# A change to a kernel

A Trainium2 kernel in Tile for eight cores. Each change is traced through the code before it is run; then its result is given, and at the end why.

## The inputs

From the reference program:

~~~python
D_MODEL = 1024
BATCH = 1
SEQ = 256
DEPTH = 2
GRID_W = 64
CTX_LEN = 256
ROPE_THETA = 10000.0
NORM_EPS = 1e-6
NEG_INF = -1e30
Q_BLOCK = 128
HEAD_DIM = 64
A_HEADS = 8
A_KV_HEADS = 2
B_HEADS = 8
B_KV_HEADS = 2
WINDOW = 128
A_Q_W = A_HEADS * HEAD_DIM
A_KV_W = A_KV_HEADS * HEAD_DIM
B_Q_W = B_HEADS * HEAD_DIM
B_KV_W = B_KV_HEADS * HEAD_DIM
EVEN_WIDTHS = (A_Q_W, A_KV_W, A_KV_W, B_Q_W, B_KV_W, B_KV_W)
EVEN_IN_W = sum(EVEN_WIDTHS)
EVEN_OUT_W = (A_HEADS + B_HEADS) * HEAD_DIM
C_HEADS = 8
C_Q_LORA = 384
C_KV_LORA = 256
C_NOPE = 128
C_ROPE = 64
C_V = 128
C_IN_W = C_Q_LORA + C_KV_LORA + C_ROPE
PEER_HEADS = 8
PEER_KEYS = 128
PEER_EXPERTS = PEER_KEYS * PEER_KEYS
PEER_KEY_DIM = 256
PEER_TOPK = 16
PEER_BLOCK = 128
N_EVEN = (DEPTH + 1) // 2
N_ODD = DEPTH // 2
kernel_name = "hybrid_gqa_swa_mla_peer_prefix_dit"
~~~

The reference program's inputs, by name, type and shape, before any split over the cores:

~~~text
x: bfloat16 [1, 256, 1024]
c: bfloat16 [1, 1024]
ctx: bfloat16 [1, 256, 1024]
c_ctx: bfloat16 [1024]
mod_w: bfloat16 [2, 1024, 6144]
mod_b: bfloat16 [2, 6144]
mix_norm: bfloat16 [2, 1024]
ffn_norm: bfloat16 [2, 1024]
even_w_in: bfloat16 [1, 1024, 1536]
even_w_out: bfloat16 [1, 1024, 1024]
a_q_norm: bfloat16 [1, 64]
a_k_norm: bfloat16 [1, 64]
b_q_norm: bfloat16 [1, 64]
b_k_norm: bfloat16 [1, 64]
b_sink: bfloat16 [1, 8]
mla_w_in: bfloat16 [1, 1024, 704]
mla_q_a_norm: bfloat16 [1, 384]
mla_kv_a_norm: bfloat16 [1, 256]
mla_w_uq: bfloat16 [1, 384, 1536]
mla_w_ukv: bfloat16 [1, 256, 2048]
mla_q_nope_norm: bfloat16 [1, 128]
mla_q_rope_norm: bfloat16 [1, 64]
mla_k_nope_norm: bfloat16 [1, 128]
mla_k_rope_norm: bfloat16 [1, 64]
mla_w_out: bfloat16 [1, 1024, 1024]
peer_w_query: bfloat16 [2, 1024, 2048]
peer_sub_keys: bfloat16 [2, 8, 2, 128, 128]
peer_u: bfloat16 [2, 16384, 1024]
peer_v: bfloat16 [2, 16384, 1024]
~~~

## The kernel

This version passes the check below. Parts that the changes do not touch are left out, as marked.

~~~python
import numpy as np
import concourse.bass as bass
from concourse import mybir
from concourse.kernels.custom_comms.mesh import (
    tile_mesh_allgather_device,
    tile_mesh_alltoall_device,
    tile_mesh_einops_device,
    tile_mesh_reducescatter_device,
)
BF = mybir.dt.bfloat16
F16 = mybir.dt.float16
F32 = mybir.dt.float32
# ... lines 13 to 16 left out
AX = mybir.AxisListType
# ... lines 18 to 34 left out
def _rope():
# ... lines 36 to 42 left out
    S = np.repeat(s, 2, axis=1)
# ... lines 44 to 55 left out
def kernel(tc, ins, outs):
    nc = tc.nc
    V, S, P, T, G = nc.vector, nc.scalar, nc.gpsimd, nc.tensor, nc.gpsimd
    sp = nc.sync
    pid = sp.partition_id()
# ... lines 61 to 76 left out
    for qt in range(2):
# ... lines 78 to 81 left out
    d_rope = nc.inline_tensor(rope_np.reshape(256, 128), name="c_rope")
    d_ropo = nc.inline_tensor(rope_own.reshape(512, 128), name="c_ropo")
    d_pc = nc.inline_tensor(pc, name="c_pc")
# ... lines 85 to 102 left out
    ):
        def acc(shape, dt=F32):
            return pacc.tile(shape, dt, name="acc")
        def mm(shape, dt=F32):
            return pmm.tile(shape, dt, name="mm")
        def tr(shape, dt=F32):
            return ptr.tile(shape, dt, name="tr")
        def after(inst, prev):
            tc.add_manual_dep(inst.ins, prev.ins.name, mybir.DependencyInfo(mybir.DependencyClass.NoSync, mybir.DependencyReason.DATA), reason="engine order")
        class Chain:
            def __init__(self, eng):
                self._eng, self._prev = eng, None
            def __getattr__(self, nm):
                f = getattr(self._eng, nm)
                def call(*a, **kw):
                    r = f(*a, **kw)
                    if self._prev is not None:
                        after(r, self._prev)
                    self._prev = r
                    return r
                return call
        fpool = tc.sbuf_pool(name="front", bufs=1, reuse_waits="tile")
        kp = fpool.__enter__()
        eps = cp.tile([128, 1], F32, name="eps")
        V.memset(eps[:], EPS)
        warm = cp.tile([128, 1], F32, name="warm")
        S.activation(warm[:], eps[:], ACT.Exp)
        idb = cp.tile([128, 128], BF, name="idb")
        idh = cp.tile([128, 128], F16, name="idh")
        idf = cp.tile([128, 128], F32, name="idf")
        pcs = cp.tile([128, 32], F32, name="pcs")
        vecs = cp.tile([37, 128], BF, name="vecs")
        vecb = cp.tile([96, 128], BF, name="vecb")
        cc = cp.tile([128, 2], BF, name="cc")
        sp.dma_start(out=cc[:, 0:1], in_=ins["c"][0].rearrange("(p o) -> p o", o=1))
        sp.dma_start(out=cc[:, 1:2], in_=ins["c_ctx"][:].rearrange("(p o) -> p o", o=1))
        modwa = wp.tile([128, 2048], BF, name="modwa", tag="tB1")
        sp.dma_start(out=modwa[:], in_=ins["mod_w"][0, :, 0:2048])
# ... lines 141 to 151 stand in the diff
        V.tensor_scalar(e1[:], e1[:], 1.0, None, op0=ALU.add)
        V.reciprocal(e1[:], e1[:])
        V.tensor_tensor(e1[:], e1[:], cc[:], op=ALU.mult)
# ... lines 155 to 166 stand in the diff
            mg = mg[:, :, 0 : 2 * n]
            tile_mesh_allgather_device(tc, mg, ms[:].rearrange("p a b -> p (a b)"), "R p f -> S p R f", replica_groups=GROUPS)
# ... lines 169 to 175 stand in the diff
        cb = (pid // 4) * 768
        w0 = ins["even_w_in"][0]
        S_off = [(cb + (pid % 4) * 128, 0, 128), (cb + 512 + ((pid % 4) // 2) * 64, 128, 64), (cb + 640 + ((pid % 4) // 2) * 64, 192, 64)]
        V.tensor_copy(win[0:1, 0, 0:1], msa[0:1, 0, 0:1])
        for off, dst, n in S_off:
            sp.dma_start(
                out=win[:, :, dst : dst + n],
                in_=w0[:, bass.ds(off, n)].rearrange("(k p) n -> p k n", p=128),
            )
        V.tensor_copy(xs[0:1, 2, 0:1], msa[0:1, 0, 0:1])
        sp.dma_start(out=xs[:, 2:4, :], in_=ins["ctx"][0].rearrange("(t p) d -> p t d", p=128))
        modwb = wp.tile([128, 4096], BF, name="modwb", tag="tB0")
        V.tensor_copy(modwb[0:1, 0:1], msa[0:1, 0, 0:1])
# ... lines 189 to 206 stand in the diff
        ones = cp.tile([128, 1], F32, name="ones")
        V.memset(ones[:], 1.0)
        nhalf = cp.tile([128, 16], F32, name="nhalf")
        V.memset(nhalf[:], -0.5)
        def rstd(dst, ss, n, tag, prev=None):
            sh = list(ss.shape)
            t = st.tile(sh, F32, name="ln_" + tag)
            d = V.tensor_scalar(t[:], ss, 1.0 / n, EPS, op0=ALU.mult, op1=ALU.add)
            if prev is not None:
                after(d, prev)
            e = nhalf[0 : sh[0], :]
            if len(sh) == 3:
                e = e[:, 0 : sh[1] * sh[2]].rearrange("p (a b) -> p a b", a=sh[1])
            else:
                e = e[:, 0 : sh[1]]
            G.tensor_tensor(dst, t[:], e, op=ALU.pow)
        vcp = tr([128, 134], BF)
        T.transpose(vcp[:, 0:37], vecs[:], idb[0:37, 0:37])
        T.transpose(vcp[:, 38:134], vecb[:], idb[0:96, 0:96])
        vc = cp.tile([128, 37], F32, name="vc")
        V.tensor_copy(vc[:], vcp[:, 0:37])
        vb = cp.tile([128, 96], F32, name="vb")
        V.tensor_copy(vb[:], vcp[:, 38:134])
        mixn = lambda l: vc[:, 8 * l : 8 * l + 8]
        ffnn = lambda l: vc[:, 16 + 8 * l : 24 + 8 * l]
        def bc(ap, shape):
            return ap.to_broadcast(shape)
        def scaled(dst, m, g, E):
            E.tensor_scalar(dst, m, 1.0, None, op0=ALU.add)
            E.tensor_tensor(dst, dst, g.unsqueeze(2).to_broadcast([128, 8, 2]), op=ALU.mult)
        mv = [cp.tile([128, 48, 2], F32, name="mv%d" % l) for l in range(2)]
        am = [cp.tile([128, 8, 2], F32, name="am%d" % l) for l in range(2)]
        af = [cp.tile([128, 8, 2], F32, name="af%d" % l) for l in range(2)]
# ... lines 240 to 244 left out
        m0, m1 = mods_of(0), mods_of(1)
# ... lines 246 to 251 left out
        def load_u(l, gates, c0, E=None):
            raws = []
            for z, gate in enumerate(gates):
                i2 = c0 + z
                u = up.tile([128, 2, 1024], BF, name="u")
                if gate is not None:
                    (E or V).tensor_copy(u[0:1, 0, 0:1], gate)
                bulk(out=u[:], in_=ins["peer_u"][l, 256 * i2 : 256 * i2 + 256].rearrange("(i j) d -> j i d", j=128))
                raws.append(u)
            return raws
        def trans_u(u, vec, prev=None):
            ut = up.tile([128, 2, 8, 128], BF, name="u")
            for ii in range(2):
                p = tr([128, 8, 128], BF)
                for k in range(8):
                    tp = T.transpose(p[:, k, :], u[:, ii, k * 128 : (k + 1) * 128], idb[:])
                    if prev is not None and ii == 0 and k == 0:
                        after(tp, prev)
                if vec and ii:
                    V.tensor_copy(ut[:, ii], p[:])
                else:
                    S.copy(ut[:, ii], p[:])
            return ut
        def load_v(l, mg, gate=None):
            v = wp.tile([128, 16, 512], BF, name="v%d" % mg)
            if gate is not None:
                V.tensor_copy(v[0:1, 0, 0:1], gate)
            for i4 in range(2):
                bulk(out=v[:, 8 * i4 : 8 * i4 + 8, :], in_=ins["peer_v"][l, 1024 * i4 : 1024 * i4 + 1024, 512 * mg : 512 * mg + 512].rearrange("(i j) d -> j i d", j=128))
            return v
        def load_q(l):
            wq = wp.tile([128, 8, 256], BF, name="wq")
            bulk(out=wq[:], in_=ins["peer_w_query"][l].rearrange("(k p) n -> p k n", p=128))
# ... lines 285 to 296 stand in the diff
        xT = wp.tile([128, 8, 512], BF, name="xT", tag="tC")
        hT = wp.tile([128, 2, 8, 512], F16, name="hT", tag="tA")
        qacc = [acc([128, 256]) for _ in range(4)]
        def x_trans(s_, prev):
            for k4 in range(2):
                p = tr([128, 4, 256], BF)
                for kk in range(4):
                    for t in range(2):
                        k = 4 * k4 + kk
                        tp = T.transpose(p[:, kk, t * 128 : (t + 1) * 128], xs[:, 2 * s_ + t, k * 128 : (k + 1) * 128], idb[:])
                        if prev and kk == 0 and t == 0:
                            after(tp, prev[2])
                xo_ = xT[:, 4 * k4 : 4 * k4 + 4, 256 * s_ : 256 * s_ + 256]
                if k4:
                    ev = V.tensor_copy(xo_, p[:])
                else:
# ... lines 313 to 319 stand in the diff
                hi_ = S.activation(hT[:, 0, k, sl_], xT[:, k, sl_], ACT.Copy, scale=m0.am[:, k, s : s + 1])
                lo_ = V.scalar_tensor_tensor(hT[:, 1, k, sl_], xT[:, k, sl_], m0.am[:, k, s : s + 1], hT[:, 0, k, sl_], op0=ALU.mult, op1=ALU.subtract)
# ... lines 322 to 360 stand in the diff
            V.tensor_scalar(gt[:, i, :], gab[:, 2 * i, :], pcs[:, 1:2], 0.125 if i == 0 else 1.0, op0=ALU.mult, op1=ALU.mult)
            V.tensor_scalar(gg[:, i, :], gab[:, 2 * i + 1, :], pcs[:, 0:1], 0.125 if i == 0 else 1.0, op0=ALU.mult, op1=ALU.mult)
        V.tensor_tensor(gg[:], gg[:], gt[:], op=ALU.add)
        Cg = cp.tile([128, 2, 3, 64], F32, name="Cg")
        Sg = cp.tile([128, 2, 3, 64], F32, name="Sg")
        gx = cp.tile([128, 3, 64], F32, name="gx")
        for h in range(3):
            gh = gg[:, h // 2, :]
            V.tensor_copy(gx[:, h, :], gh)
            for t in range(2):
                V.tensor_tensor(Cg[:, t, h, :], rope[:, t, 0, :], gh, op=ALU.mult)
                V.tensor_tensor(Sg[:, t, h, 0::2], rope[:, t, 1, 0::2], gg[:, h // 2, 1::2], op=ALU.mult)
                V.tensor_tensor(Sg[:, t, h, 1::2], rope[:, t, 1, 1::2], gg[:, h // 2, 0::2], op=ALU.mult)
        snk = cp.tile([128, 2], F32, name="snk")
        sn16 = kp.tile([128, 2, 8], F32, name="sn16")
# ... lines 376 to 381 stand in the diff
        modw1 = wp.tile([128, 6144], BF, name="modw1", tag="tD")
        bulk(out=modw1[:], in_=ins["mod_w"][1])
        io8 = cp.tile([128, 128, 8], F16, name="io8")
# ... lines 385 to 479 stand in the diff
            for kt in range(4):
                for hl in range(2):
                    T.matmul(op[hs, 0:256], lhsT=vhl[:, hl, kt, :], rhs=pT[:, h, kt, :], start=(kt == 0 and hl == 0), stop=(kt == 3 and hl == 1))
            for kt in range(2):
                for hl in range(2):
                    T.matmul(op[hs, 256:512], lhsT=vhl[:, hl, 2 + kt, :], rhs=pT[:, h, 4 + kt, :], start=(kt == 0 and hl == 0), stop=(kt == 1 and hl == 1))
        osd = kp.tile([128, 8, 2, 64], F16, name="osd")
        opv = op[:].rearrange("p (s c t) -> p s c t", s=2, c=8)
# ... lines 488 to 512 stand in the diff
            v = lambda q: q.rearrange("p k (s t) -> p k s t", s=ns)
            bcs = lambda q: q.unsqueeze(3).to_broadcast([128, 8, ns, nt // ns])
            sqt = st.tile([128, 8, 64], F32, name="gtmp")
            sv = sqt[:, :, 0:nt]
            V.tensor_tensor(sv, x, x, op=ALU.mult)
            p = tr([64, 1])
            for k in range(8):
                T.matmul(p[0:nt, :], lhsT=sv[:, k, :], rhs=ones[:, 0:1], start=(k == 0), stop=(k == 7))
            hw = st.tile([128, 8, 64], F32, name="hw")
            hv = hw[:, :, 0:nt]
            V.tensor_tensor(v(hv), v(x), bcs(a), op=ALU.mult)
            rs = st.tile([64, 1], F32, name="rsn")
            rstd(rs[0:nt, :], p[0:nt, :], 1024, "n%d" % nt)
            rp = tr([128, 64])
            T.matmul(rp[:, 0:nt], lhsT=rs[0:nt, :].to_broadcast([nt, 128]), rhs=idf[0:nt, 0:nt], start=True, stop=True)
            V.tensor_tensor(hv, hv, rp[:, 0:nt].unsqueeze(1).to_broadcast([128, 8, nt]), op=ALU.mult)
            V.tensor_tensor(v(dst), v(hv), bcs(b), op=ALU.add)
            return hv
        def norm_low(dst, hv, hi, b, nt):
            ns = b.shape[2]
            v = lambda q: q.rearrange("p k (s t) -> p k s t", s=ns)
# ... lines 534 to 540 stand in the diff
        def peer_(kp, l, w, x, a, b, nt, hls):
            NT = 8 * nt
            ntt = nt // 16
            np_ = 2
            pw = nt // 2
            nt2 = ntt // 2
            n8 = 8 * nt
            w0 = n8
            h2s = kp.tile([128, 512], F16, name="h2s")
            h2v = h2s[:, 0:n8].rearrange("p (k t) -> p k t", k=8)
            hw = norm_mod(h2v, x, a, b, nt, "f%d" % l)
            h2a_ = wp.tile([128, 8 * 1024], F16, name="h2a", tag="tD")
            h2a = h2a_[:, 0 : 8 * w0].rearrange("p (r f) -> p r f", r=8)
            h2r = [h2a[:, :, 0:n8].rearrange("p r (k t) -> p r k t", k=8)]
            tile_mesh_allgather_device(tc, h2a, h2s[:, 0:w0], "R p f -> S p R f", replica_groups=GROUPS)
            if hls == 2:
                h2l = kp.tile([128, 512], F16, name="h2l")
                norm_low(h2l[:, 0:n8].rearrange("p (k t) -> p k t", k=8), hw, h2v, b, nt)
                h2b = h2a_[:, 8 * w0 : 8 * (w0 + n8)].rearrange("p (r f) -> p r f", r=8)
# ... lines 560 to 566 stand in the diff
                for p_ in range(2):
                    for k in range(8):
                        lastq = T.matmul(qps[p_][:, 0:NT], lhsT=w.wq[:, k, p_ * 128 : (p_ + 1) * 128], rhs=h2r[hl][:, :, k, :], start=(hl == 0 and k == 0), stop=(hl == hls - 1 and k == 7))
            for p_ in range(2):
                qo = [qT[:, z, p_, 0:NT].rearrange("p (g s q) -> p s g q", s=8, g=ntt) for z in range(2)]
                qi = qps[p_][:, 0:NT].rearrange("p (s g q) -> p s g q", s=8, g=ntt)
                S.copy(qo[0], qi)
                nc.vector.tensor_tensor(qo[1], qi, qo[0], op=ALU.subtract)
            sv = []
            for tt in range(ntt):
                if tt % nt2 == 0:
                    ps = (mm if tt == 0 else acc)([128, 2, 2, 128])
                for p_ in range(2):
                    for hl in range(2):
                        lt = qT[:, hl, p_, 128 * tt : 128 * tt + 128]
                        T.matmul(ps[:, tt % nt2, p_, :], lhsT=lt, rhs=w.kT[:, p_, :], start=(hl == 0), stop=(hl == 1))
                    sv.append(ps[:, tt % nt2, p_, :])
            V = Chain(nc.vector)
# ... lines 585 to 630 left out
                be = kp.tile([128, nt2, 16], F32, name="be")
# ... lines 632 to 656 left out
                tile_mesh_einops_device(tc, rcv[:], snd[:].rearrange("p t x k -> p (t x) k"), rearrange="R (S q) a k -> S q a R k", sizes={"S": 8}, replica_groups=GROUPS)
# ... lines 658 to 661 left out
            def spread(pt, rcv):
                ijg = kp.tile([128, 3, pw], F16, name="ijg%d" % pt)
                ps = tr([128, 3, pw], F16)
# ... lines 665 to 669 left out
            def gates(pt, ijg, pause, gpool=2):
                gs = wp.tile([128, 8, 16 * pw], F16, name="gs", tag="tB%d" % pt)
                gsv = gs[:].rearrange("p s (i t) -> p s i t", i=16)
                for g in range(pw // 8):
# ... lines 674 to 680 left out
                    for q4 in range(2):
                        ps = mm([128, 4, 128])
# ... lines 683 to 690 left out
            def experts(uord, eord, i0=0, i1=16):
                for i in range(i0, i1):
                    ps = acc([128, 512])
# ... lines 694 to 706 left out
            def down(pt, mg, vord):
# ... lines 708 to 716 left out
                for mi in range(4):
                    dst = ys[:, :, mi, pw * pt : pw * pt + pw]
                    src = pss[mi][:].rearrange("p (s t) -> p s t", s=8)
# ... lines 720 to 731 left out
            r1 = select(1, lambda: box.append(gates(0, spread(0, r0)[0], none)))
# ... lines 733 to 748 left out
            if l == 0:
                gsrc = g1[0:1, 0, 0, 0:1]
                nx_.mwin = wp.tile([128, 8, 704], BF, name="mwin", tag="tD")
                V.tensor_copy(nx_.mwin[0:1, 0, 0:1], gsrc)
                bulk(out=nx_.mwin[:], in_=ins["mla_w_in"][0].rearrange("(k p) n -> p k n", p=128))
                nx_.raw1 += load_u(1, [gsrc] * 3, 5, V)
                nx_.wuq = wp.tile([128, 3, 192], BF, name="wuq")
                bulk(out=nx_.wuq[:], in_=ins["mla_w_uq"][0].rearrange("(k p) n -> p k n", p=128))
                nx_.wukv = wp.tile([128, 2, 256], BF, name="wukv")
                bulk(out=nx_.wukv[:], in_=ins["mla_w_ukv"][0].rearrange("(k p) n -> p k n", p=128))
                nx_.w1 = K()
                nx_.w1.wq, nx_.sk1 = load_q(1)
            gate(1, g1)
            if l == 0:
                nx_.mwo = wp.tile([128, 8, 1024], BF, name="mwo", tag="tC")
                bulk(out=nx_.mwo[:], in_=ins["mla_w_out"][0].rearrange("(r p) n -> p r n", p=128))
            down(0, 1, {})
            down(1, 0, {})
            reduce(0)
# ... lines 768 to 774 stand in the diff
        y0, mw = peer(0, w0_, x1[:], m0.af, m0.sf, 64, 2)
        scaled(am[1][:], mv[1][:, 8:16, :], mixn(1), G)
        scaled(af[1][:], mv[1][:, 32:40, :], ffnn(1), G)
        mw.w1.uts = [trans_u(mw.raw1[c], True, mw.vm) for c in range(3)]
        mw.w1.v = [load_v(1, mg, y0[0:1, 4, 0:1]) for mg in range(2)]
        x2 = st.tile([128, 8, 64], F32, name="x2", tag="xst")
        gated_add(x2[:], x1[:], m0.gf, y0, 64)
        mpool = tc.sbuf_pool(name="mla", bufs=1, reuse_waits="tile")
        kp = mpool.__enter__()
        mwin, wuq, wukv, mwo, raw1, w1_ = mw.mwin, mw.wuq, mw.wukv, mw.mwo, mw.raw1, mw.w1
        w1_.kT = trans_q(mw.sk1)
        ropo = cp.tile([64, 2, 64], F32, name="ropo")
        sp.dma_start(out=ropo[:], in_=d_ropo[bass.ds(pid * 64, 64), :].rearrange("p (c n) -> p c n", c=2))
        gm_ = cp.tile([128, 384], BF, name="gmla")
        for o_, nm_, n_ in ((0, "mla_q_nope_norm", 128), (128, "mla_q_rope_norm", 64), (192, "mla_k_nope_norm", 128), (320, "mla_k_rope_norm", 64)):
            sp.dma_start(out=gm_[:, o_ : o_ + n_], in_=ins[nm_][0:1, :].to_broadcast([128, n_]))
        scl = 192.0**-0.5
        gqs = cp.tile([128, 192], F32, name="gqs")
        V.tensor_scalar(gqs[:], gm_[:, 0:192], scl, None, op0=ALU.mult)
        gks = cp.tile([128, 192], F32, name="gks")
        V.tensor_copy(gks[:], gm_[:, 192:384])
        Cq = cp.tile([128, 2, 64], F32, name="Cq")
        Sq = cp.tile([128, 2, 64], F32, name="Sq")
        gpe = gqs[:, 128:192]
        for t in range(2):
            V.tensor_tensor(Cq[:, t], rope[:, t, 0, :], gpe, op=ALU.mult)
            V.tensor_tensor(Sq[:, t, 0::2], rope[:, t, 1, 0::2], gpe[:, 1::2], op=ALU.mult)
            V.tensor_tensor(Sq[:, t, 1::2], rope[:, t, 1, 1::2], gpe[:, 0::2], op=ALU.mult)
# ... lines 803 to 807 left out
        junk = kp.tile([128, 384], BF, name="junk")
# ... lines 809 to 832 left out
        ps = tr([128, 288], F16)
# ... lines 834 to 851 left out
        for qt in range(2):
# ... lines 853 to 858 left out
        for kt in range(4):
# ... lines 860 to 869 left out
        for qt in range(2):
# ... lines 871 to 878 left out
        for kt in range(4):
# ... lines 880 to 883 left out
        ps = tr([128, 2, 256], F16)
        for qt in range(2):
# ... lines 886 to 889 left out
        ps = tr([128, 512], F16)
        for kt in range(4):
# ... lines 892 to 897 left out
        for qt in range(2):
# ... lines 899 to 905 left out
            ps = tr([128, 4, 128], F16)
# ... lines 907 to 913 left out
        for kt in range(4):
# ... lines 915 to 939 left out
        sp.dma_start(out=out[0].rearrange("(r p) d -> p r d", r=8), in_=xg[:])
~~~

## The check

Each version is built for the chip and then run in the instruction-level simulator with its race detector on. The run must end, and the outputs must be finite and agree with the reference within bounds. A version can fail by a data race, a semaphore race, a deadlock, NaN or inf, wrong values, a read of memory that it has not written, or a refusal by the build. The simulator fills memory that was never written with NaN and refuses most reads of bytes that still belong to an earlier tile. Tile gives a tile its slot at its first write; tiles of one tag take their slots in the order in which the code first writes them, while other ready work may be reordered; a deadlock over slots is found when the kernel is built.

## Change 1, to the kernel above

~~~diff
--- before.py
+++ after.py
@@ -141,11 +141,19 @@
         sp.dma_start(out=idb[:], in_=d_idb[:, :])
         xs = wp.tile([128, 4, 1024], BF, name="xs", tag="tD")
         sp.dma_start(out=xs[:, 0:2, :], in_=ins["x"][0].rearrange("(t p) d -> p t d", p=128))
+        sp.dma_start(out=pcs[:], in_=d_pc[bass.ds(pid, 1), :].to_broadcast([128, 32]))
         S.dma_start(out=vecs[0:16, :], in_=ins["mix_norm"][:, :].rearrange("l (k p) -> (l k) p", p=128))
         S.dma_start(out=vecs[16:32, :], in_=ins["ffn_norm"][:, :].rearrange("l (k p) -> (l k) p", p=128))
         S.dma_start(out=vecb[:], in_=ins["mod_b"][:, :].rearrange("l (k p) -> (l k) p", p=128))
         S.dma_start(out=vecs[32:35, :], in_=ins["mla_q_a_norm"][:, :].rearrange("l (k p) -> (l k) p", p=128))
         S.dma_start(out=vecs[35:37, :], in_=ins["mla_kv_a_norm"][:, :].rearrange("l (k p) -> (l k) p", p=128))
+        rope = cp.tile([128, 2, 2, 64], F32, name="rope")
+        S.dma_start(out=rope[:], in_=d_rope[:, :].rearrange("(t p) (c n) -> p t c n", p=128, c=2))
+        gab = cp.tile([128, 4, 64], BF, name="gab")
+        for n_, nm in enumerate(["a_q_norm", "b_q_norm", "a_k_norm", "b_k_norm"]):
+            S.dma_start(out=gab[:, n_, :], in_=ins[nm][0:1, :].to_broadcast([128, 64]))
+        sink8 = cp.tile([128, 8], BF, name="sink8")
+        S.dma_start(out=sink8[:], in_=ins["b_sink"][0:1, :].to_broadcast([128, 8]))
         e1 = cp.tile([128, 2], F32, name="e1")
         V.tensor_scalar(e1[:], cc[:], -1.0, 80.0, op0=ALU.mult, op1=ALU.min)
         S.activation(e1[:], e1[:], ACT.Exp)
@@ -155,12 +163,14 @@
         sl = cp.tile([128, 2, 2], F16, name="sl")
         V.tensor_copy(sl[:, 0], e1[:])
         V.tensor_tensor(sl[:, 1], e1[:], sl[:, 0], op=ALU.subtract)
-        def mods_part(mw, n, tag):
+        def mods_part(mw, n, tag, prev=None):
             ps = tr([128, n, 2, 2])
             for b in range(n):
                 T.matmul(ps[:, b].rearrange("p a b -> p (a b)"), lhsT=mw[:, b * 128 : (b + 1) * 128], rhs=sl[:].rearrange("p a b -> p (a b)"), start=True, stop=True)
             ms = cp.tile([128, n, 2], F32, name="ms" + tag)
-            V.tensor_reduce(ms[:], ps[:].rearrange("p b h s -> p b s h"), axis=AX.X, op=ALU.add)
+            d = V.tensor_reduce(ms[:], ps[:].rearrange("p b h s -> p b s h"), axis=AX.X, op=ALU.add)
+            if prev is not None:
+                after(d, prev)
             return ms
         def mods_gather(ms, n, tag):
             mg = kp.tile([128, 8, 2 * n if n == 16 else 96], F32, name="mg" + tag, tag="mga" if n == 16 else "mgb")
@@ -169,7 +179,7 @@
             return mg
         def mods_sum(dst, mg, n, b0, E):
             E.tensor_reduce(dst, mg.rearrange("p r (b s) -> p b s r", s=2), axis=AX.X, op=ALU.add)
-            E.tensor_tensor(dst, dst, vb[:, b0 : b0 + n].unsqueeze(2).to_broadcast([128, n, 2]), op=ALU.add)
+            return E.tensor_tensor(dst, dst, vb[:, b0 : b0 + n].unsqueeze(2).to_broadcast([128, n, 2]), op=ALU.add)
         msa = mods_part(modwa, 16, "a")
         mga = mods_gather(msa, 16, "a")
         win = kp.tile([128, 8, 256], BF, name="win")
@@ -189,18 +199,10 @@
         sp.dma_start(out=modwb[:], in_=ins["mod_w"][0, :, 2048:6144])
         sp.dma_start(out=idf[:], in_=d_idf[:, :])
         sp.dma_start(out=idh[:], in_=d_idh[:, :])
-        sp.dma_start(out=pcs[:], in_=d_pc[bass.ds(pid, 1), :].to_broadcast([128, 32]))
-        rope = cp.tile([128, 2, 2, 64], F32, name="rope")
-        sp.dma_start(out=rope[:], in_=d_rope[:, :].rearrange("(t p) (c n) -> p t c n", p=128, c=2))
         sel = kp.tile([4, 2, 128], F32, name="sel")
         sp.dma_start(out=sel[:], in_=d_sel[:, :].rearrange("p (s n) -> p s n", s=2))
         mask = kp.tile([128, 2, 256], BF, name="mask")
         sp.dma_start(out=mask[:], in_=d_msk[bass.ds((pid // 4) * 128, 128), :].rearrange("p (t k) -> p t k", t=2))
-        gab = cp.tile([128, 4, 64], BF, name="gab")
-        for n_, nm in enumerate(["a_q_norm", "b_q_norm", "a_k_norm", "b_k_norm"]):
-            sp.dma_start(out=gab[:, n_, :], in_=ins[nm][0:1, :].to_broadcast([128, 64]))
-        sink8 = cp.tile([128, 8], BF, name="sink8")
-        sp.dma_start(out=sink8[:], in_=ins["b_sink"][0:1, :].to_broadcast([128, 8]))
         xo = kp.tile([64, 1024], BF, name="xo")
         sp.dma_start(out=xo[0:32, :], in_=ins["x"][0, bass.ds(pid * 32, 32), :])
         sp.dma_start(out=xo[32:64, :], in_=ins["ctx"][0, bass.ds(pid * 32, 32), :])
@@ -285,12 +287,14 @@
             sk = wp.tile([128, 2, 128], BF, name="sk")
             bulk(out=sk[:], in_=ins["peer_sub_keys"][l, 0].rearrange("a n k -> n a k"))
             return wq, sk
-        def trans_q(sk):
+        def trans_q(sk, prev=None):
             kT = wp.tile([128, 2, 128], BF, name="kT")
             p = tr([128, 2, 128], BF)
             for a in range(2):
                 T.transpose(p[:, a, :], sk[:, a, :], idb[:])
-            V.tensor_copy(kT[:], p[:])
+            d = V.tensor_copy(kT[:], p[:])
+            if prev is not None:
+                after(d, prev)
             return kT
         raw0 = load_u(0, [mga[0:1, 0, 0:1]] + [None] * 7, 0)
         uts0 = []
@@ -313,7 +317,7 @@
                     ev = S.copy(xo_, p[:])
                 if prev:
                     after(ev, prev[1 if k4 else 0])
-        def x_proj(s):
+        def x_proj(s, prev=None):
             out_ = []
             for k in range(8):
                 sl_ = slice(256 * s, 256 * s + 256)
@@ -322,39 +326,10 @@
                 for hl in range(2):
                     for t in range(2 * s, 2 * s + 2):
                         qm = T.matmul(qacc[t][:], lhsT=hT[:, hl, k, t * 128 : (t + 1) * 128], rhs=win[:, k, :], start=(hl == 0 and k == 0), stop=(hl == 1 and k == 7))
+                        if k == 0 and hl == 0 and prev is not None:
+                            after(qm, prev)
                 out_.append((hi_, lo_, qm))
             return out_
-        x_trans(0, None)
-        mods_sum(mv[0][:, 0:16, :], mga, 16, 0, V)
-        scaled(am[0][:], mv[0][:, 8:16, :], mixn(0), V)
-        pl = x_proj(0)
-        x_trans(1, pl[3])
-        msb = mods_part(modwb, 32, "b")
-        mgb = mods_gather(msb, 32, "b")
-        shl = kp.tile([128, 8, 4], F16, name="shl")
-        V.tensor_copy(shl[:, :, 0:2], m0.sm)
-        V.tensor_tensor(shl[:, :, 2:4], m0.sm, shl[:, :, 0:2], op=ALU.subtract)
-        sw4 = tr([4, 256])
-        for k in range(8):
-            sm_ = T.matmul(sw4[:], lhsT=shl[:, k, :], rhs=win[:, k, :], start=(k == 0), stop=(k == 7))
-            if k == 0:
-                after(sm_, pl[7][2])
-        sws = kp.tile([4, 256], F32, name="sws")
-        V.tensor_copy(sws[:], sw4[:])
-        swp = tr([128, 2, 256])
-        for s in range(2):
-            T.matmul(swp[:, s, :], lhsT=sel[:, s, :], rhs=sws[:], start=True, stop=True)
-        swb = kp.tile([128, 2, 256], F32, name="swb")
-        S.copy(swb[:], swp[:])
-        hi_, lo_, qm = x_proj(1)[7]
-        junk = kp.tile([128, 1024], BF, name="junk")
-        ss0 = kp.tile([128, 4], F32, name="ss0")
-        for t in range(4):
-            after(S.activation(junk[:], xs[:, t, :], ACT.Square, accum_out=ss0[:, t : t + 1]), hi_)
-        rs0 = kp.tile([128, 4], F32, name="rs0")
-        rstd(rs0[:], ss0[:], 1024, "a", lo_)
-        V = Chain(nc.vector)
-        V._prev = lo_
         gg = cp.tile([128, 2, 64], F32, name="gg")
         gt = kp.tile([128, 2, 64], F32, name="gt")
         for i in range(2):
@@ -376,6 +351,40 @@
         V.tensor_tensor(sn16[:], pcs[:, 2:18].rearrange("p (h j) -> p h j", h=2), sink8[:].unsqueeze(1).to_broadcast([128, 2, 8]), op=ALU.mult)
         V.tensor_reduce(snk[:], sn16[:], axis=AX.X, op=ALU.add)
         V.tensor_tensor(snk[:], snk[:], pcs[:, 18:20], op=ALU.add)
+        junk = kp.tile([128, 1024], BF, name="junk")
+        ss0 = kp.tile([128, 4], F32, name="ss0")
+        rs0 = kp.tile([128, 4], F32, name="rs0")
+        def stats(s, prev=None):
+            for t in range(2 * s, 2 * s + 2):
+                a_ = S.activation(junk[:], xs[:, t, :], ACT.Square, accum_out=ss0[:, t : t + 1])
+                if prev is not None:
+                    after(a_, prev)
+        x_trans(0, None)
+        stats(0)
+        mods_sum(mv[0][:, 0:16, :], mga, 16, 0, V)
+        scaled(am[0][:], mv[0][:, 8:16, :], mixn(0), V)
+        pl = x_proj(0)
+        x_trans(1, pl[3])
+        stats(1, pl[7][0])
+        rstd(rs0[:], ss0[:], 1024, "a")
+        msb = mods_part(modwb, 32, "b")
+        mgb = mods_gather(msb, 32, "b")
+        shl = kp.tile([128, 8, 4], F16, name="shl")
+        V.tensor_copy(shl[:, :, 0:2], m0.sm)
+        V.tensor_tensor(shl[:, :, 2:4], m0.sm, shl[:, :, 0:2], op=ALU.subtract)
+        sw4 = tr([4, 256])
+        for k in range(8):
+            sm_ = T.matmul(sw4[:], lhsT=shl[:, k, :], rhs=win[:, k, :], start=(k == 0), stop=(k == 7))
+            if k == 0:
+                after(sm_, pl[7][2])
+        sws = kp.tile([4, 256], F32, name="sws")
+        V.tensor_copy(sws[:], sw4[:])
+        swp = tr([128, 2, 256])
+        for s in range(2):
+            T.matmul(swp[:, s, :], lhsT=sel[:, s, :], rhs=sws[:], start=True, stop=True)
+        swb = kp.tile([128, 2, 256], F32, name="swb")
+        S.copy(swb[:], swp[:])
+        hi_, lo_, qm = x_proj(1)[7]
         V = nc.vector
         wout = wp.tile([128, 8, 1024], BF, name="wout", tag="tC")
         bulk(out=wout[:], in_=ins["even_w_out"][0].rearrange("(r p) n -> p r n", p=128))
@@ -385,95 +394,114 @@
         bulk(out=io8[:], in_=d_io8[:, :].rearrange("p (a b) -> p a b", b=8))
         wq0, sk0 = load_q(0)
         vv0 = [load_v(0, mg) for mg in range(2)]
+        V = Chain(nc.vector)
+        V._prev = lo_
         qkv = kp.tile([128, 4, 256], F32, name="qkv")
-        for t in range(4):
-            V.scalar_tensor_tensor(qkv[:, t, :], qacc[t][:], rs0[:, t : t + 1], swb[:, t // 2, :], op0=ALU.mult, op1=ALU.add)
-        sq = kp.tile([128, 4, 192], F32, name="sq")
-        V.tensor_tensor(sq[:], qkv[:, :, 0:192], qkv[:, :, 0:192], op=ALU.mult)
         ssq = kp.tile([128, 4, 3], F32, name="ssq")
-        V.tensor_reduce(ssq[:], sq[:].rearrange("p t (h d) -> p t h d", d=64), axis=AX.X, op=ALU.add)
         rsk = kp.tile([128, 4], F32, name="rsk")
-        rstd(rsk[:], ssq[:, :, 2], 64, "b")
         rsq = kp.tile([128, 2, 4], F32, name="rsq")
-        rstd(rsq[:], ssq[:, :, 0:2].rearrange("p t h -> p h t"), 64, "e")
-        r1 = kp.tile([128, 4, 3, 64], F32, name="r1", tag="sq")
-        r2 = kp.tile([128, 2, 3, 64], F32, name="r2")
+        r1 = kp.tile([128, 4, 3, 64], F32, name="r1")
+        kn = kp.tile([128, 4, 2, 64], F32, name="kn")
+        vhl = kp.tile([128, 2, 4, 64], F16, name="vhl")
+        qkT = kp.tile([128, 2, 512], F32, name="qkT")
         qv = qkv[:, :, 0:192].rearrange("p t (h d) -> p t h d", d=64)
-        V.tensor_tensor(r1[:, 0:2], qv[:, 0:2], Cg[:], op=ALU.mult)
-        for t in range(2):
-            V.tensor_tensor(r2[:, t, :, 0::2], qv[:, t, :, 1::2], Sg[:, t, :, 0::2], op=ALU.mult)
-            V.tensor_tensor(r2[:, t, :, 1::2], qv[:, t, :, 0::2], Sg[:, t, :, 1::2], op=ALU.mult)
-            V.tensor_tensor(r1[:, 2 + t], qv[:, 2 + t], gx[:], op=ALU.mult)
-        V.tensor_tensor(r1[:, 0:2], r1[:, 0:2], r2[:], op=ALU.add)
-        kn = kp.tile([128, 4, 2, 64], F32, name="kn")
-        for d in range(2):
-            V.tensor_tensor(kn[:, :, d, :], r1[:, :, 2, :], rsk[:].unsqueeze(2).to_broadcast([128, 4, 64]), op=ALU.mult)
-        for c in range(5):
+        def heads(s):
+            ts_ = slice(2 * s, 2 * s + 2)
+            for t in range(2 * s, 2 * s + 2):
+                V.scalar_tensor_tensor(qkv[:, t, :], qacc[t][:], rs0[:, t : t + 1], swb[:, s, :], op0=ALU.mult, op1=ALU.add)
+            sq = kp.tile([128, 2, 192], F32, name="sq", tag="sqh")
+            V.tensor_tensor(sq[:], qkv[:, ts_, 0:192], qkv[:, ts_, 0:192], op=ALU.mult)
+            V.tensor_reduce(ssq[:, ts_], sq[:].rearrange("p t (h d) -> p t h d", d=64), axis=AX.X, op=ALU.add)
+            rstd(rsk[:, ts_], ssq[:, ts_, 2], 64, "b")
+            rstd(rsq[:, :, ts_], ssq[:, ts_, 0:2].rearrange("p t h -> p h t"), 64, "e")
+            if s == 0:
+                r2 = kp.tile([128, 2, 3, 64], F32, name="r2", tag="sqh")
+                V.tensor_tensor(r1[:, 0:2], qv[:, 0:2], Cg[:], op=ALU.mult)
+                for t in range(2):
+                    V.tensor_tensor(r2[:, t, :, 0::2], qv[:, t, :, 1::2], Sg[:, t, :, 0::2], op=ALU.mult)
+                    V.tensor_tensor(r2[:, t, :, 1::2], qv[:, t, :, 0::2], Sg[:, t, :, 1::2], op=ALU.mult)
+                V.tensor_tensor(r1[:, 0:2], r1[:, 0:2], r2[:], op=ALU.add)
+            else:
+                V.tensor_tensor(r1[:, 2:4], qv[:, 2:4], gx[:].unsqueeze(1).to_broadcast([128, 2, 3, 64]), op=ALU.mult)
+            V.tensor_copy(vhl[:, 0, ts_], qkv[:, ts_, 192:256])
+            for d in range(2):
+                V.tensor_tensor(kn[:, ts_, d, :], r1[:, ts_, 2, :], rsk[:, ts_].unsqueeze(2).to_broadcast([128, 2, 64]), op=ALU.mult)
+            for w in (1, 0):
+                p = tr([128, 256])
+                for t in range(2):
+                    tt = 2 * s + t
+                    T.transpose(p[:, t * 128 : (t + 1) * 128], (kn[:, tt] if w else r1[:, tt, 0:2, :]).rearrange("p a b -> p (a b)"), idf[:])
+                S.copy(qkT[:, w, 256 * s : 256 * s + 256], p[:])
+        heads(0)
+        for c in range(2):
             uts0.append(trans_u(raw0[c], False, qm))
-        vhl = kp.tile([128, 2, 4, 64], F16, name="vhl")
-        V.tensor_copy(vhl[:, 0], qkv[:, :, 192:256])
-        V.tensor_tensor(vhl[:, 1], qkv[:, :, 192:256], vhl[:, 0], op=ALU.subtract)
-        qkT = kp.tile([128, 2, 512], F32, name="qkT")
-        for w in range(2):
-            p = tr([128, 512])
-            for t in range(4):
-                T.transpose(p[:, t * 128 : (t + 1) * 128], (kn[:, t] if w else r1[:, t, 0:2, :]).rearrange("p a b -> p (a b)"), idf[:])
-            if w:
-                V.tensor_copy(qkT[:, w, :], p[:])
-            else:
-                S.copy(qkT[:, w, :], p[:])
-        xop = tr([128, 8, 64], BF)
-        for k in range(8):
-            T.transpose(xop[:, k, :], xo[:, k * 128 : (k + 1) * 128], idb[0:64, 0:64])
-        xst = st.tile([128, 8, 64], F32, name="xst")
-        V.tensor_copy(xst[:], xop[:])
+        heads(1)
+        nsk = kp.tile([128, 2], F32, name="nsk")
+        nc.vector.tensor_scalar(nsk[:], snk[:], -1.0, None, op0=ALU.mult)
         mx = kp.tile([128, 2, 4], F32, name="mx")
         nm = kp.tile([128, 2, 4], F32, name="nm")
         es = kp.tile([128, 2, 4], F32, name="es")
         zz = kp.tile([128, 2, 4], F32, name="zz")
         pr = wp.tile([128, 2, 4, 512], F16, name="pr", tag="tB0")
+        pT = wp.tile([128, 2, 6, 256], F16, name="pT", tag="tA")
+        units = [(h, u) for h in range(2) for u in range(3)]
         sps = {}
-        for h in range(2):
+        for h, u in units:
             hs = slice(64 * h, 64 * h + 64)
-            for qt in range(2):
-                p = acc([128, 512])
-                T.matmul(p[:], lhsT=qkT[hs, 0, qt * 128 : qt * 128 + 128], rhs=qkT[hs, 1, :], start=True, stop=False, skip_group_check=True)
-                T.matmul(p[:, 0:256], lhsT=idb[:], rhs=mask[:, qt, :], start=False, stop=True, skip_group_check=True)
-                V.reduce_max(mx[:, h, qt : qt + 1], p[:], axis=AX.X)
-                sps[h, qt] = p[:]
-            p = mm([128, 2, 256])
-            for qt in range(2):
-                T.matmul(p[:, qt, :], lhsT=qkT[hs, 0, 256 + qt * 128 : 384 + qt * 128], rhs=qkT[hs, 1, 256:512], start=True, stop=True)
-                sps[h, 2 + qt] = p[:, qt, :]
-            V.reduce_max(mx[:, h, 2:4], p[:], axis=AX.X)
-            sb = snk[:, h : h + 1].to_broadcast([128, 4])
-            V.tensor_tensor(mx[:, h], mx[:, h], rsq[:, h], op=ALU.mult)
-            V.tensor_tensor(mx[:, h], mx[:, h], sb, op=ALU.max)
-            V.tensor_scalar(nm[:, h], mx[:, h], -1.0, None, op0=ALU.mult)
-            V.tensor_tensor(es[:, h], sb, mx[:, h], op=ALU.subtract)
-            for qt in range(4):
-                n = 512 if qt < 2 else 256
-                S.activation(pr[:, h, qt, 0:n], sps[h, qt], ACT.Exp, bias=nm[:, h, qt : qt + 1], scale=rsq[:, h, qt : qt + 1], accum_out=zz[:, h, qt : qt + 1])
-            S.activation(es[:, h], es[:, h], ACT.Exp)
-            V.tensor_tensor(zz[:, h], zz[:, h], es[:, h], op=ALU.add)
-            V.reciprocal(zz[:, h], zz[:, h])
-        mods_sum(mv[0][:, 16:48, :], mgb, 32, 16, V)
-        scaled(af[0][:], mv[0][:, 32:40, :], ffnn(0), V)
-        pT = wp.tile([128, 2, 6, 256], F16, name="pT", tag="tA")
-        for h in range(2):
-            for qt in range(4):
-                n = 512 if qt < 2 else 256
-                V.tensor_scalar(pr[:, h, qt, 0:n], pr[:, h, qt, 0:n], zz[:, h, qt : qt + 1], None, op0=ALU.mult)
-                nk = n // 128
-                p = tr([128, 4, 128], F16)
+            if u < 2:
+                p = acc([128, 1, 512])
+                T.matmul(p[:, 0], lhsT=qkT[hs, 0, u * 128 : u * 128 + 128], rhs=qkT[hs, 1, :], start=True, stop=False, skip_group_check=True)
+                T.matmul(p[:, 0, 0:256], lhsT=idb[:], rhs=mask[:, u, :], start=False, stop=True, skip_group_check=True)
+            else:
+                p = mm([128, 2, 256])
+                for qt in range(2):
+                    T.matmul(p[:, qt, :], lhsT=qkT[hs, 0, 256 + qt * 128 : 384 + qt * 128], rhs=qkT[hs, 1, 256:512], start=True, stop=True)
+            sps[h, u] = p
+        def s_max(h, u):
+            p = sps[h, u]
+            q0, nq = (u, 1) if u < 2 else (2, 2)
+            V.tensor_reduce(mx[:, h, q0 : q0 + nq], p[:], axis=AX.X, op=ALU.max, negate=True)
+            for q in range(q0, q0 + nq):
+                V.tensor_scalar(nm[:, h, q : q + 1], mx[:, h, q : q + 1], rsq[:, h, q : q + 1], nsk[:, h : h + 1], op0=ALU.mult, op1=ALU.min)
+            for q in range(q0, q0 + nq):
+                S.activation(pr[:, h, q, 0 : p.shape[2]], p[:, q - q0, :], ACT.Exp, bias=nm[:, h, q : q + 1], scale=rsq[:, h, q : q + 1], accum_out=zz[:, h, q : q + 1])
+                S.activation(es[:, h, q : q + 1], snk[:, h : h + 1], ACT.Exp, bias=nm[:, h, q : q + 1])
+        def s_norm(h, u):
+            q0, nq = (u, 1) if u < 2 else (2, 2)
+            z = zz[:, h, q0 : q0 + nq]
+            V.tensor_tensor(z, z, es[:, h, q0 : q0 + nq], op=ALU.add)
+            V.reciprocal(z, z)
+            n = 512 if u < 2 else 256
+            nk = n // 128
+            for q in range(q0, q0 + nq):
+                V.tensor_scalar(pr[:, h, q, 0:n], pr[:, h, q, 0:n], zz[:, h, q : q + 1], None, op0=ALU.mult)
+            p = tr([128, 4, 128], F16)
+            for q in range(q0, q0 + nq):
                 for kt in range(nk):
-                    T.transpose(p[:, kt, :], pr[:, h, qt, kt * 128 : (kt + 1) * 128], idh[:])
-                k0 = 0 if qt < 2 else 4
-                dst = pT[:, h, k0 : k0 + nk, (qt % 2) * 128 : (qt % 2) * 128 + 128]
-                if qt % 2:
-                    V.tensor_copy(dst, p[:, 0:nk, :])
-                else:
-                    S.copy(dst, p[:, 0:nk, :])
+                    T.transpose(p[:, (q - q0) * 2 + kt, :], pr[:, h, q, kt * 128 : (kt + 1) * 128], idh[:])
+            return p
+        def s_evac(h, u, p):
+            if u < 2:
+                dst = pT[:, h, 0:4, 128 * u : 128 * u + 128]
+                src = p[:]
+            else:
+                dst = pT[:, h, 4:6, :].rearrange("p k (q t) -> p q k t", q=2)
+                src = p[:].rearrange("p (q k) t -> p q k t", q=2)
+            if u == 1:
+                V.tensor_copy(dst, src)
+            else:
+                S.copy(dst, src)
+        tps = {}
+        for i in range(8):
+            if i < 6:
+                s_max(*units[i])
+            if 1 <= i < 7:
+                tps[i - 1] = s_norm(*units[i - 1])
+            if i == 3:
+                V.tensor_tensor(vhl[:, 1], qkv[:, :, 192:256], vhl[:, 0], op=ALU.subtract)
+            if i >= 2:
+                s_evac(*units[i - 2], tps[i - 2])
+        V = nc.vector
         op = mm([128, 512])
         for h in range(2):
             hs = slice(64 * h, 64 * h + 64)
@@ -488,25 +516,34 @@
         for s in range(2):
             sl_ = slice(32 * s, 32 * s + 32)
             S.copy(osd[:, :, 0, sl_], opv[:, s])
-            V.tensor_tensor(osd[:, :, 1, sl_], opv[:, s], osd[:, :, 0, sl_], op=ALU.subtract)
+            osl = V.tensor_tensor(osd[:, :, 1, sl_], opv[:, s], osd[:, :, 0, sl_], op=ALU.subtract)
         orc = kp.tile([128, 8, 128], F16, name="orc")
         tile_mesh_alltoall_device(tc, orc[:], osd[:].rearrange("p c h t -> p c (h t)"), replica_groups=GROUPS)
-        msc = mods_part(modw1, 48, "c")
+        msc = mods_part(modw1, 48, "c", osl)
         mgc = mods_gather(msc, 48, "c")
-        kT0 = trans_q(sk0)
-        for c in range(5, 7):
+        kT0 = trans_q(sk0, osl)
+        for c in range(2, 5):
             uts0.append(trans_u(raw0[c], True))
+        xop = tr([128, 8, 64], BF)
+        for k in range(8):
+            T.transpose(xop[:, k, :], xo[:, k * 128 : (k + 1) * 128], idb[0:64, 0:64])
+        xst = st.tile([128, 8, 64], F32, name="xst")
+        V.tensor_copy(xst[:], xop[:])
+        mods_sum(mv[0][:, 16:48, :], mgb, 32, 16, V)
+        scaled(af[0][:], mv[0][:, 32:40, :], ffnn(0), V)
         att = mm([128, 8, 64])
         for m in range(8):
             for r in range(8):
                 for hl in range(2):
                     T.matmul(att[:, m, :], lhsT=wout[:, r, m * 128 : (m + 1) * 128], rhs=orc[:, r, 64 * hl : 64 * hl + 64], start=(r == 0 and hl == 0), stop=(r == 7 and hl == 1))
-        def gated_add(dst, x, g, y, nt):
+        def gated_add(dst, x, g, y, nt, prev=None):
             ns = g.shape[2]
             v = lambda a: a.rearrange("p k (s t) -> p k s t", s=ns)
             tmp = st.tile([128, 8, 64], F32, name="gtmp")
             tv = tmp[:, :, 0:nt]
-            V.tensor_tensor(v(tv), v(y), g.unsqueeze(3).to_broadcast([128, 8, ns, nt // ns]), op=ALU.mult)
+            d = V.tensor_tensor(v(tv), v(y), g.unsqueeze(3).to_broadcast([128, 8, ns, nt // ns]), op=ALU.mult)
+            if prev is not None:
+                after(d, prev)
             V.tensor_tensor(dst, x, tv, op=ALU.add)
         def norm_mod(dst, x, a, b, nt, tag):
             ns = a.shape[2]
@@ -534,7 +571,7 @@
             V.tensor_tensor(hv, hv, hi, op=ALU.subtract)
             V.tensor_tensor(v(dst), v(hv), b.unsqueeze(3).to_broadcast([128, 8, ns, nt // ns]), op=ALU.add)
         x1 = st.tile([128, 8, 64], F32, name="x1")
-        gated_add(x1[:], xst[:], m0.gm, att[:], 64)
+        gated_add(x1[:], xst[:], m0.gm, att[:], 64, mods_sum(mv[1][:], mgc, 48, 48, V))
         def peer(l, w, x, a, b, nt, hls):
             with tc.sbuf_pool(name="peer%d" % l, bufs=1, reuse_waits="tile") as kp:
                 return peer_(kp, l, w, x, a, b, nt, hls)
@@ -560,7 +597,8 @@
                 tile_mesh_allgather_device(tc, h2b, h2l[:, 0:n8], "R p f -> S p R f", replica_groups=GROUPS)
                 h2r.append(h2b.rearrange("p r (k t) -> p r k t", k=8))
             if l == 0:
-                uts0.append(trans_u(raw0[7], True))
+                for c in range(5, 8):
+                    uts0.append(trans_u(raw0[c], True))
             qT = kp.tile([128, 2, 2, 512], F16, name="qTp")
             qps = [mm([128, 512]) for _ in range(2)]
             for hl in range(hls):
@@ -768,7 +806,6 @@
             down(1, 1, {})
             reduce(1)
             return yr[:].rearrange("p g m t -> p (g m) t"), nx_
-        mods_sum(mv[1][:], mgc, 48, 48, V)
         fpool.__exit__(None, None, None)
         w0_ = K()
         w0_.wq, w0_.kT, w0_.uts, w0_.v = wq0, kT0, uts0, vv0
~~~

### Trace

1. The diff, in its order.
 - Loads: `pcs` moves earlier on `sp`; `rope`, `gab` and `sink8` move to the `S` queue.
 - `mods_part`, `trans_q`, `gated_add` and `x_proj` take `prev`; `mods_sum` returns its last instruction.
 - The `gg`/`Cg`/`Sg`/`snk` block moves ahead of `x_trans(0, None)`; the squares become `stats(s)`; `rstd` for `rs0` loses its edge.
 - `Chain` starts after the weight loads, with `V._prev = lo_`.
 - `heads(s)` halves the q/k work; `sq` and `r2` share tag `sqh`; `r1` gets its own slot.
 - Softmax becomes six units in a three-stage loop (`s_max`, `s_norm`, `s_evac`); tags `acc`, `mm`, `tr`, `tB0`, `tA`.
 - `mods_sum` of `mgb` moves below `mgc = mods_gather(msc, 48, "c")`; `mods_sum` of `mgc` moves up before `gated_add`.
 - `uts0` is filled as 0-1, 2-4, 5-7.

2. Loads. `pcs` uses `bass.ds(pid, 1)`, and `pid = sp.partition_id()`; the load stays on `sp`. The sources moved to `S` use no `pid`. They are plain copies without a cast (`gab` and `sink8` are BF as before), so an Activation queue may issue them. All are written in the code before the moved `gg` block reads them, under the same names.

3. Moved `gg` block. Its reads are `gab`, `pcs`, `rope` and `sink8`, all from step 2. `V` is plain `nc.vector` there, so no chain edge can point at something later. `rs0` and `ss0` are declared before `stats`. `stats(0)` fills columns 0-1, `stats(1, pl[7][0])` columns 2-3, on an edge between two ScalarE instructions; `rstd(rs0...)` follows both. `xs` under `tD` still gets all its reads before `modw1` is written.

4. Chain start. `lo_` is bound by `x_proj(1)[7]` before `V._prev = lo_`. `heads`, `s_max` and the others read the enclosing `V`, which is the Chain when they are called. Could the chain trap something needed by its head? The copies into `sws` and `shl` are unchained and depend on `mga`, `win` and `sel` only. No cycle.

5. `heads(0)` by hand: `ts_` = 0:2. `qkv[:, 0:2]` come from `qacc[0..1]`, `rs0` and `swb[:, 0]`. `sq` is [128,2,192] F32, 1536 bytes; `r2` is 2·3·64·4 = 1536 bytes. `r2` is first written after the reduction that last reads `sq`, in chain order; `sq` of `heads(1)` comes after `r1 += r2`. One slot serves the three in turn. `ssq[:, ts_, 2]` gives [128,2], so `e` is `nhalf[:, 0:2]`; the rearranged one is [128,2,2], so `e` is four columns split by a=2. Both operands of the GpSimd `pow` are in SBUF, as GpSimd requires.
 `heads(1)`: `gx` unsqueezed to [128,2,3,64] matches `qv[:, 2:4]`. `vhl[:, 0]`, `kn` and `r1` are each filled for t = 0..3 across the calls. `qkT[:, w, 0:256]` then `256:512` fill all 512 columns.
 Space: old `sq` tag 3072 plus `r2` 1536; new `r1` 3072 plus `sqh` 1536; only `nsk` is added.

6. Score banks. Four `acc` tiles [128,1,512] F32 are 2048 bytes, one bank each. `qacc` held four such tiles live at once, so four slots exist; tiles 1-2 reuse slots freed by `heads(0)`, 3-4 those freed by `heads(1)`. The two `mm` tiles [128,2,256] match the two held at once by `qps`. `op = mm(...)` waits only for the exps of an earlier unit. The mask matmul has start=False over columns 0:256, onto bits set by the start=True matmul before it: an add.

7. Softmax values. `tensor_reduce(... op=ALU.max, negate=True)` leaves -max, of width 1 or 2. `nm = min(-max·rsq, -snk)` equals the old -max(max·rsq, snk), as `rsq` is positive. Both pointer scalars are F32, as the Trainium skill's VectorE page requires of a pair. `es = exp(snk + nm)` equals the old form, with an exponent at most 0. The reduction has one PSUM input, and the exp writes SBUF.

8. Loop by hand. i=0: `s_max(0,0)`. i=1: `s_max(0,1)`, `s_norm(0,0)`. i=2: `s_max(0,2)`, `s_norm(0,1)`, `s_evac(0,0)`. i=3 adds the low part of `vhl`, after both `heads` calls. i=6: `s_norm(1,2)`, `s_evac(1,1)`; i=7: `s_evac(1,2)`. Is a `tr` slot trapped? Transposes of unit i-1 may wait for the evacuation of i-2, which on `V` sits after `s_norm(i-1)`'s vector work; that work waits on exps, not on those transposes. Even a single slot would move.

9. Layout for u=2: q=2 writes p slots 0,1 and q=3 slots 2,3. `src` "p (q k) t" and `dst` "p k (q t) -> p q k t" are both [128,2,2,128], landing in `pT[:, h, 4:6]`. For u<2 all four key tiles go to columns 128u. The `pT` read `4 + kt` gets written bytes.

10. Tag `mgb` with one slot: does `mgc` wait on a reader that comes later in the code? Yes: the gather for `mgc` needs `mgb` released, and the last reader is now `mods_sum(mv[0][:, 16:48, :], mgb, 32, 16, V)` below it. Does that reader need `mgc`? It needs `mgb`, `vb` and `mv`, and its `V` is `nc.vector` without a chain. Release follows all accessors, and ready work may be reordered ahead of the gather. The edges given to `msc` and `kT0` point back to `osl`, not to the gather. No loop closes in the printed lines; the gather helper's own body is left out.

11. The new `gated_add` edge: its multiply follows `mods_sum(mv[1]...)`, which follows `mgc`, which follows step 10's reader. `x1` feeds none of these. `m0.gm` comes from the moved `mods_sum`, traced before `gated_add`. `mgc` is read before `fpool.__exit__`.

12. `uts0`: tag `u` order remains `raw0` 0-7, uts 0-7, and the printed later `raw1` loads follow. Each transpose frees one raw slot for the next. The trio in `peer_` uses the outer `V`, already reset to `nc.vector`. `xop` and `xst` are written before `gated_add`.

13. Weighing. Nothing followed to a fault. The riskiest access is the `mgb`/`mgc` slot inversion, closed by `mods_sum` on `mgb` being independent of the gather and unchained; a build deadlock there is the remaining doubt. A pass is forecast.

Verdict before the run: it passes the check (chance of passing: 77 in 100).

### Result

The version passed the check.

## Why change 1 passed

A near version deadlocked:

~~~text
concourse.bass_interp.DeadlockException: Deadlock detected!
Tile r1_516 (needed by I-531, InstTensorTensor from kernel.py::118) is waiting for a slot of tag 'sq' of pool 'front' (bufs=1); all of that tag's slots are held by sq_512.
If the tiles on a line above must be live at the same time, raise bufs= for their tag or give some of them another tag.
Core 0, ins I-532, InstTensorTensor from kernel.py::118 deadlocked waiting for instruction I-531, InstTensorTensor from kernel.py::118 to start in instruction I-532
Core 0, ins I-533, InstTensorTensor from kernel.py::118 deadlocked waiting for instruction I-532, InstTensorTensor from kernel.py::118 to start in instruction I-533
[cut]
~~~

From that version to this one (the hunks that bear on the fault; 7 others are left out):

~~~diff
--- before.py
+++ after.py
@@ -394,10 +398,8 @@
         V._prev = lo_
         qkv = kp.tile([128, 4, 256], F32, name="qkv")
-        sq = kp.tile([128, 4, 192], F32, name="sq")
         ssq = kp.tile([128, 4, 3], F32, name="ssq")
         rsk = kp.tile([128, 4], F32, name="rsk")
         rsq = kp.tile([128, 2, 4], F32, name="rsq")
-        r1 = kp.tile([128, 4, 3, 64], F32, name="r1", tag="sq")
-        r2 = kp.tile([128, 2, 3, 64], F32, name="r2")
+        r1 = kp.tile([128, 4, 3, 64], F32, name="r1")
         kn = kp.tile([128, 4, 2, 64], F32, name="kn")
         vhl = kp.tile([128, 2, 4, 64], F16, name="vhl")
@@ -408,9 +410,11 @@
             for t in range(2 * s, 2 * s + 2):
                 V.scalar_tensor_tensor(qkv[:, t, :], qacc[t][:], rs0[:, t : t + 1], swb[:, s, :], op0=ALU.mult, op1=ALU.add)
-            V.tensor_tensor(sq[:, ts_], qkv[:, ts_, 0:192], qkv[:, ts_, 0:192], op=ALU.mult)
-            V.tensor_reduce(ssq[:, ts_], sq[:, ts_].rearrange("p t (h d) -> p t h d", d=64), axis=AX.X, op=ALU.add)
+            sq = kp.tile([128, 2, 192], F32, name="sq", tag="sqh")
+            V.tensor_tensor(sq[:], qkv[:, ts_, 0:192], qkv[:, ts_, 0:192], op=ALU.mult)
+            V.tensor_reduce(ssq[:, ts_], sq[:].rearrange("p t (h d) -> p t h d", d=64), axis=AX.X, op=ALU.add)
             rstd(rsk[:, ts_], ssq[:, ts_, 2], 64, "b")
             rstd(rsq[:, :, ts_], ssq[:, ts_, 0:2].rearrange("p t h -> p h t"), 64, "e")
             if s == 0:
+                r2 = kp.tile([128, 2, 3, 64], F32, name="r2", tag="sqh")
                 V.tensor_tensor(r1[:, 0:2], qv[:, 0:2], Cg[:], op=ALU.mult)
                 for t in range(2):
~~~

The tightest place is the slot sharing in `heads(s)`. Each call declares its own `sq` under tag `sqh`, `r2` takes the same tag, and `r1` has its own slot. On the Chain the order is: `sq` of `heads(0)` written and reduced, `r2` written, `r1 += r2`, then `sq` of `heads(1)`. Each holder's last access precedes the next holder's first write, so one slot of 1536 bytes serves three tiles.

The near version declared one [128,4,192] `sq` outside `heads`, with `r1` under `tag="sq"`. `heads(0)` writes `r1[:, 0:2]`, which needs the slot. `sq` cannot be released until `heads(1)` has written and reduced `sq[:, ts_]`, and the Chain puts those after the `r1` write. The message reports the wait: `r1_516`, needed by I-531, waits for a slot held by `sq_512`, and I-532 and I-533 wait behind I-531. That I-531 is the `Cg` multiply into `r1` is likely; the message names its tile and its kind, not its operands.

The rule is the message's slot line plus the release rule that a tile's slot is freed after all its accessors. The original kernel also put `r1` under `tag="sq"`, but one reduction read all of `sq` before `r1` was first written.

On a chip. No chip run of this version is shown, and a pass in the simulator leaves that open.

The trace in hindsight. The forecast was right. Step 5 decided it: it followed `sq`, `r2` and the second `sq` through one slot in chain order, with 1536 bytes each.

Step 4 is false in "depend on `mga`, `win` and `sel` only". `sws` copies `sw4`, whose first matmul also has `after(sm_, pl[7][2])`; `mods_sum` adds `vb`; and `sel` feeds `swp`, not `sws`. No cycle follows from these.

Step 7 gives two wrong reasons for sound results: its equality for `nm` holds whatever the sign of `rsq`, and the VectorE page asks a pair of pointer scalars for one shared dtype, not for F32.

Step 10 rested on the left-out gather helper, step 11 on the left-out definition of `m0.gm`, step 12 on the unprinted buffer count of the `u` pool. The pass settles the `mgb`/`mgc` build doubt for this version.

To carry over. When a whole-tile computation is split into per-half calls on an ordered chain, check every pair of tiles sharing a one-slot tag: the first holder's last access, including the second call's, must precede the other's first write.
